# A change to a kernel

A Trainium2 kernel in Tile for eight cores. Each change is traced through the code before it is run; then its result is given, and at the end why.

## The inputs

From the reference program:

~~~python
D_MODEL = 2048
BATCH = 1
SEQ = 256
DEPTH = 1
CHUNK = 64
N_META = 16
D_MIX = D_MODEL
ATTN_WIDTH = D_MIX // 2
N_DIFF_HEADS = 8
DIFF_HEAD_DIM = ATTN_WIDTH // (2 * N_DIFF_HEADS)
V_HEAD_DIM = 2 * DIFF_HEAD_DIM
ROT_DIM = DIFF_HEAD_DIM // 4
ROPE_THETA = 500000.0
Q_BLOCK = 128
SSD_WIDTH = D_MIX - ATTN_WIDTH
SSD_HEAD_DIM = 64
N_SSD_HEADS = SSD_WIDTH // SSD_HEAD_DIM
N_SSD_GROUPS = 2
HEADS_PER_GROUP = N_SSD_HEADS // N_SSD_GROUPS
D_STATE = 128
CONV_WIDTH = 4
CONV_DIM = SSD_WIDTH + 2 * N_SSD_GROUPS * D_STATE
D_FF = 5632
EPS = 1e-6
IN_PROJ_DIM = 3 * ATTN_WIDTH + SSD_WIDTH + CONV_DIM + N_SSD_HEADS
kernel_name = "hymba_diffattn_ssd_macaron_block"
_first_inputs = setup_float32
~~~

The reference program's inputs, by name, type and shape, before any split over the cores:

~~~text
x: bfloat16 [1, 256, 2048]
meta_tokens: bfloat16 [16, 2048]
ffn1_norm: bfloat16 [1, 2048]
ffn1_w_gate: bfloat16 [1, 2048, 5632]
ffn1_w_up: bfloat16 [1, 2048, 5632]
ffn1_w_down: bfloat16 [1, 5632, 2048]
mix_norm: bfloat16 [1, 2048]
w_in: bfloat16 [1, 2048, 5648]
q_norm: bfloat16 [1, 64]
k_norm: bfloat16 [1, 64]
lambda_q1: bfloat16 [1, 64]
lambda_k1: bfloat16 [1, 64]
lambda_q2: bfloat16 [1, 64]
lambda_k2: bfloat16 [1, 64]
attn_out_norm: bfloat16 [1, 128]
conv_w: bfloat16 [1, 4, 1536]
conv_b: bfloat16 [1, 1536]
dt_bias: bfloat16 [1, 16]
a_log: bfloat16 [1, 16]
d_skip: bfloat16 [1, 16]
ssd_norm: bfloat16 [1, 1024]
w_out: bfloat16 [1, 2048, 2048]
ffn2_norm: bfloat16 [1, 2048]
ffn2_w_gate: bfloat16 [1, 2048, 5632]
ffn2_w_up: bfloat16 [1, 2048, 5632]
ffn2_w_down: bfloat16 [1, 5632, 2048]
~~~

## The kernel

This version passes the check below. Parts that the changes do not touch are left out, as marked.

~~~python
from contextlib import ExitStack
import numpy as np
import ml_dtypes
from concourse import mybir
import concourse.bass as bass
F32 = mybir.dt.float32
BF = mybir.dt.bfloat16
AF = mybir.ActivationFunctionType
OP = mybir.AluOpType
AX = mybir.AxisListType
RG = [list(range(8))]
T = 272
NM = 16
TS = (0, 16, 144)
OWN = ((0, 16), (16, 144), (144, 272))
FFC = 704
EPS = 1e-6
NEG = -1e30
def input_shard_spec():
    c = ("core_a", "core_b", "hbm")
    col = (None, None, c)
    return {
        "ffn1_w_gate": col, "ffn1_w_up": col, "ffn1_w_down": col,
        "ffn2_w_gate": col, "ffn2_w_up": col, "ffn2_w_down": col,
        "w_out": col,
    }
def _consts():
    bf = ml_dtypes.bfloat16
    ident = np.eye(128, dtype=np.float32)
    tri = np.triu(np.ones((128, 128), np.float32))
    ct = np.concatenate([tri, np.ones((128, 256), np.float32)], axis=1)
    negm = np.where(tri > 0, 0.0, NEG).astype(np.float32)
    blk = np.zeros((128, 128), np.float32)
    blk[:64, :64] = 1.0 / 64
    blk[64:, 64:] = 1.0 / 64
    perm = np.zeros((128, 128), np.float32)
    for b in (0, 64):
        for i in range(8):
            perm[b + 8 + i, b + i] = 1.0
            perm[b + i, b + 8 + i] = 1.0
    am = np.zeros((128, 64), np.float32)
    am[:64, :] = NEG
    big = np.concatenate([ident, ct, -negm, blk, perm, am], axis=1).astype(bf)
    inv = np.power(500000.0, -np.arange(0, 16, 2, dtype=np.float32) / 16)
    ang = np.arange(T, dtype=np.float32)[:, None] * inv[None, :]
    cos, sin = np.cos(ang).T, np.sin(ang).T
    C = np.ones((128, T), np.float32)
    S = np.zeros((128, T), np.float32)
    for b in (0, 64):
        C[b:b + 8] = cos
        C[b + 8:b + 16] = cos
        S[b:b + 8] = -sin
        S[b + 8:b + 16] = sin
    valid = np.ones((128, 8), np.float32)
    valid[16:, 0:2] = 0.0
    rope = np.concatenate([C, S, valid], axis=1).astype(np.float32)
    return big, rope
def kernel(tc, ins, outs):
    nc = tc.nc
    ET = mybir.EngineType
    with tc.manual_schedule(engines={ET.PE, ET.Activation, ET.Pool, ET.SP}):
        _body(tc, nc, ins, outs)
def _body(tc, nc, ins, outs):
    big_np, rope_np = _consts()
    big_d = nc.inline_tensor(big_np, name="cbig")
    rope_d = nc.inline_tensor(rope_np, name="crope")
    TT = nc.vector.tensor_tensor
    TSc = nc.vector.tensor_scalar
    STT = nc.vector.scalar_tensor_tensor
    mm = nc.tensor.matmul
    with tc.sbuf_pool(name="wp", bufs=3) as wp, tc.sbuf_pool(name="cp", bufs=1) as cp, \
            tc.psum_pool(name="pp", bufs=8) as pp:
        fstack, mstack = ExitStack(), ExitStack()
        fp = fstack.enter_context(tc.sbuf_pool(name="fp", bufs=1))
        def ps(dt=F32):
            return pp.tile([128, 512] if dt == F32 else [128, 1024], dt, tag="ps", name="ps")
        def sync_dep(inst, on):
            tc.add_manual_dep(inst.ins, on.ins.name, mybir.DependencyInfo(mybir.DependencyClass.Sync, mybir.DependencyReason.DATA),
                              reason="dma pacing")
        x = ins["x"][0]
        xv = x.rearrange("(a p) f -> p a f", p=128)
        win = cp.tile([128, 16, 7 * 128], BF, name="win")
        x_sb = win[:].rearrange("p k f -> p (k f)")[:, 0:4096].rearrange("p (a f) -> p a f", a=2)
        attall = cp.tile([128, 8, 256], BF, name="attall")
        ssdall = cp.tile([128, 8, 256], BF, name="ssdall")
        meta_sb = attall[0:16, :, :].rearrange("p r f -> p (r f)")
        junk = ssdall[:].rearrange("p r f -> p (r f)")
        big = cp.tile([128, big_np.shape[1]], BF, name="big")
        rows1 = cp.tile([16, 128], BF, name="rows1")
        meta2 = cp.tile([128, 256], BF, name="meta2")
        nc.scalar.dma_start(out=big[:, 0:128], in_=big_d[:, 0:128])
        nc.scalar.dma_start(out=rows1[:], in_=ins["ffn1_norm"][0].rearrange("(k f) -> k f", f=128))
        nc.scalar.dma_start(out=meta2[:], in_=ins["meta_tokens"].rearrange("t (g f) -> (t g) f", g=8))
        for hf in range(2):
            for a in range(2):
                nc.sync.dma_start(out=x_sb[:, a, hf * 1024:hf * 1024 + 1024], in_=xv[:, a, hf * 1024:hf * 1024 + 1024])
        ident = big[:, 0:128]
        ct = big[:, 128:512]
        posm = big[:, 512:640]
        blk = big[:, 640:768]
        perm = big[:, 768:896]
        am = big[:, 896:960]
        stream = []
        BUDGET = 3.7
        def wdma(out, in_, cost, after=None):
            d = nc.sync.dma_start(out=out, in_=in_)
            tot = cost
            for prev, c in reversed(stream):
                if tot + c > BUDGET:
                    sync_dep(d, prev)
                    break
                tot += c
            if after is not None:
                sync_dep(d, after)
            stream.append((d, cost))
        def wtile():
            return wp.tile([128, 16 * FFC], BF, tag="w", name="w")
        def gu_parts(names):
            tiles = [wtile() for _ in names]
            views = [t[:].rearrange("p (k f) -> p k f", k=16) for t in tiles]
            srcs = [ins[n][0].rearrange("(k p) f -> p k f", p=128) for n in names]
            return views, srcs
        def load_d(name, after=None):
            t = wtile()
            v = t[:].rearrange("p (k f) -> p k f", k=44)
            s = ins[name][0].rearrange("(r f) c -> r f c", r=8)
            for R in range(8):
                wdma(v[:, R * 5:R * 5 + 5, :], s[R, 0:640, :].rearrange("(j p) c -> p j c", p=128), 1.0, after if R == 0 else None)
            for h in range(2):
                wdma(v[h * 64:h * 64 + 64, 40:44, :], ins[name][0].rearrange("(s h f) c -> h f s c", h=2, s=4)[h, 640:704, :, :], 0.4)
            return v
        (g1, u1), gus = gu_parts(("ffn1_w_gate", "ffn1_w_up"))
        for lo, hi in ((0, 384), (384, 704)):
            for kg in range(0, 16, 4):
                for v, s in zip((g1, u1), gus):
                    wdma(v[:, kg:kg + 4, lo:hi], s[:, kg:kg + 4, lo:hi], 1.1)
        d1 = load_d("ffn1_w_down")
        rows = cp.tile([64, 128], BF, name="rows")
        nc.gpsimd.memset(rows[:], 0.0)
        pidg = nc.gpsimd.partition_id()
        grpg = pidg // 4
        nc.gpsimd.dma_start(out=meta_sb, in_=ins["meta_tokens"][:, :])
        nc.gpsimd.dma_start(out=big[:, 128:], in_=big_d[:, 128:])
        def row(i, n, src):
            nc.gpsimd.dma_start(out=rows[i:i + n, :], in_=src)
        cw = ins["conv_w"][0]
        cb = ins["conv_b"]
        xo = cp.tile([128, 2, 256], BF, name="xo")
        mo = cp.tile([16, 256], BF, name="mo")
        row(16, 2, ins["mix_norm"][0].rearrange("(k f) -> k f", f=128)[bass.ds(pidg * 2, 2), :])
        row(18, 2, ins["ffn2_norm"][0].rearrange("(k f) -> k f", f=128)[bass.ds(pidg * 2, 2), :])
        row(20, 1, ins["attn_out_norm"][:, :])
        row(21, 1, ins["ssd_norm"][:, bass.ds(pidg * 128, 128)])
        row(22, 4, cw[:, bass.ds(pidg * 128, 128)])
        row(26, 4, cw[:, bass.ds(grpg * 128 + 1024, 128)])
# ... lines 156 to 162 left out
        hv = cp.tile([128, 6], BF, name="hv")
# ... lines 164 to 166 left out
        lamv = cp.tile([128, 4, 64], BF, name="lamv")
# ... lines 168 to 171 left out
        onesb = cp.tile([128, 128], BF, name="onesb")
        nc.vector.memset(onesb[:], 1.0)
        onesf = cp.tile([128, 128], F32, name="onesf")
        nc.vector.memset(onesf[:], 1.0)
        epsc = cp.tile([128, 1], F32, name="epsc")
        nc.vector.memset(epsc[:], EPS)
        mhalf = cp.tile([128, 8], F32, name="mhalf")
        nc.vector.memset(mhalf[:], -0.5)
        warmt = cp.tile([128, 512], BF, name="warmt")
        nc.vector.memset(warmt[:], 0.0)
        def warm(n, cols=512):
            p = ps()
            for _ in range(n):
                mm(p[:, 0:cols], lhsT=onesb[:], rhs=warmt[:, 0:cols], start=True, stop=True)
        warm(8)
        ident32 = cp.tile([128, 128], F32, name="ident32")
# ... lines 188 to 191 left out
        wf1 = cp.tile([128, 16], F32, name="wf1")
        nc.vector.tensor_copy(out=wf1[:], in_=p[:, 0:16])
        xT = fp.tile([128, 16, T], BF, name="xT")
# ... lines 195 to 209 left out
        ss = cp.tile([128, 3], F32, name="ss")
# ... lines 211 to 214 left out
        def rstd_cols(ss_ap, n, width):
            v = cp.tile([128, 3], F32, tag="rs_v", name="rs_v", bufs=2)
            TSc(out=v[:, 0:n], in0=ss_ap, scalar1=1.0 / width, scalar2=EPS, op0=OP.mult, op1=OP.add)
            r = cp.tile([128, 3], F32, tag="rs_r", name="rs_r", bufs=2)
            nc.gpsimd.tensor_tensor(out=r[:, 0:n], in0=v[:, 0:n], in1=mhalf[:, 0:n], op=OP.pow)
            return r
        def bcast_rows(r, n, out_sb, owns):
            dg = cp.tile([128, 3, 128], F32, tag="dg", name="dg", bufs=2)
            TT(out=dg[:, 0:n, :], in0=ident32[:].unsqueeze(1).broadcast_to([128, n, 128]),
               in1=r[:, 0:n].unsqueeze(2).broadcast_to([128, n, 128]), op=OP.mult)
            p = ps()
            for i, (a, b) in enumerate(owns):
                mm(p[:, a:b], lhsT=onesf[:], rhs=dg[:, i, 0:b - a], start=True, stop=True)
            nc.vector.tensor_copy(out=out_sb, in_=p[:, 0:owns[-1][1]])
# ... lines 229 to 231 left out
        rope = cp.tile([128, rope_np.shape[1]], F32, name="rope")
        ctab, stab = rope[:, 0:T], rope[:, T:2 * T]
        valid = rope[:, 2 * T:2 * T + 6]
        wdt = cp.tile([128, 16, 2], BF, name="wdt")
        wv = ins["w_in"][0].rearrange("(r h p) f -> h p r f", p=128, h=2)
        winv = win[:].rearrange("p (r h) f -> p h r f", h=2)
        BX, BB, BC, BZ, BK, BQ, BV = range(7)
# ... lines 239 to 247 left out
        wout = cp.tile([128, 16, 256], BF, name="wout")
# ... lines 249 to 251 left out
        h0 = cp.tile([128, 2, T], F32, name="h0")
        colv = cp.tile([128, 64], F32, name="colv")
        def col(i):
            return colv[:, i:i + 1]
        dgc = cp.tile([128, 12, 128], BF, name="dgc")
        wpr = cp.tile([128, 2], F32, name="wpr")
        hvf = cp.tile([128, 6], F32, name="hvf")
        ls = cp.tile([128, 2], F32, name="ls")
        dsk = cp.tile([128, 1], F32, name="dsk")
        tabs = {BQ: cp.tile([128, 2, T], F32, name="tcsq"), BK: cp.tile([128, 2, T], F32, name="tcsk")}
        xr = {b: cp.tile([128, T + 3], BF, name="xr%d" % b) for b in (BX, BB, BC)}
        vtok = cp.tile([128, 3, 128], BF, name="vtok")
        xdt = cp.tile([128, 3, 2, 64], BF, name="xdt")
        def prep_pe():
            p = ps(BF)
            nc.tensor.transpose(p[:, 0:64], rows[:], ident[0:64, 0:64])
            nc.vector.tensor_copy(out=colv[:], in_=p[:, 0:64])
            p = ps(BF)
            pv = p[:, 0:2 * T].rearrange("p (a t) -> p a t", a=2)
            for i in range(2):
                sl = slice(i * 128, i * 128 + 128)
                nc.tensor.transpose(pv[:, i, 0:16], mo[:, sl], ident[0:16, 0:16])
                nc.tensor.transpose(pv[:, i, 16:144], xo[:, 0, sl], ident)
                nc.tensor.transpose(pv[:, i, 144:272], xo[:, 1, sl], ident)
            nc.vector.tensor_copy(out=h0[:], in_=pv)
            nc.vector.tensor_copy(out=wn[:], in_=colv[:, 37:39])
        wn = cp.tile([128, 2], BF, name="wn")
        aexp = cp.tile([128, 2], F32, name="aexp")
        sca = cp.tile([128, 4], F32, name="sca")
        def prep_pe2():
            p = ps()
            mm(p[:, 0:2], lhsT=perm, rhs=wn[:], start=True, stop=True)
            nc.vector.tensor_copy(out=wpr[:], in_=p[:, 0:2])
        def prep_lam():
            nc.vector.tensor_copy(out=hvf[:], in_=hv[:])
            lt = cp.tile([128, 2, 64], F32, name="lt")
            lv = lamv[:].rearrange("p (a b) d -> p a b d", b=2)
            TT(out=lt[:], in0=lv[:, :, 0, :], in1=lv[:, :, 1, :], op=OP.mult)
            nc.vector.tensor_reduce(out=ls[:], in_=lt[:], axis=AX.X, op=OP.add)
            nc.scalar.preload_act_table_set("natural_log_exp_and_others")
            nc.scalar.activation(out=aexp[:], in_=hvf[:, 2:4], func=AF.Exp)
            elam = cp.tile([128, 2], F32, name="elam")
            nc.scalar.activation(out=elam[:], in_=ls[:], func=AF.Exp)
            nlam = cp.tile([128, 1], F32, name="nlam")
            TT(out=nlam[:], in0=elam[:, 1:2], in1=elam[:, 0:1], op=OP.subtract)
            TSc(out=nlam[:], in0=nlam[:], scalar1=-0.2, scalar2=None, op0=OP.add)
            lab = cp.tile([128, 1], F32, name="lab")
            STT(out=lab[:], in0=nlam[:], scalar=-1.0, in1=nlam[:], op0=OP.mult, op1=OP.max)
            TSc(out=lab[:], in0=lab[:], scalar1=1.0, scalar2=None, op0=OP.max)
            nc.vector.reciprocal(out=sca[:, 0:1], in_=lab[:])
            TT(out=sca[:, 1:2], in0=sca[:, 0:1], in1=nlam[:], op=OP.mult)
            TSc(out=lab[:], in0=sca[:, 0:1], scalar1=sca[:, 0:1], scalar2=EPS, op0=OP.mult, op1=OP.mult)
            TSc(out=sca[:, 2:3], in0=lab[:], scalar1=1e-37, scalar2=None, op0=OP.max)
            TSc(out=lab[:], in0=sca[:, 0:1], scalar1=1.8446743e19, scalar2=None, op0=OP.mult)
            TT(out=sca[:, 3:4], in0=lab[:], in1=lab[:], op=OP.mult)
        def prep_rest():
            nc.vector.tensor_copy(out=dsk[0:64, :], in_=hvf[0:64, 4:5])
            nc.vector.tensor_copy(out=dsk[64:128, :], in_=hvf[64:128, 5:6])
            for i in range(12):
                TSc(out=dgc[:, i, :], in0=ident, scalar1=col(22 + i), scalar2=None, op0=OP.mult)
            for i, (b, sc) in enumerate(((BQ, 0.125), (BK, 1.0))):
                TSc(out=tabs[b][:, 0, :], in0=ctab, scalar1=col(37 + i), scalar2=sc, op0=OP.mult, op1=OP.mult)
                TSc(out=tabs[b][:, 1, :], in0=stab, scalar1=wpr[:, i:i + 1], scalar2=sc, op0=OP.mult, op1=OP.mult)
            for b in (BX, BB, BC):
                nc.vector.memset(xr[b][:, 0:3], 0.0)
            nc.vector.memset(vtok[:, 0, :], 0.0)
        def ffn_act(pg, pu, rbc, N, out, rows_=128):
            gs = cp.tile([128, T], F32, tag="gs", name="gs", bufs=2)
            us = cp.tile([128, T], F32, tag="us", name="us", bufs=2)
            sg = gs
            R = rows_
            TT(out=gs[0:R, 0:N], in0=pg, in1=rbc[0:R, :], op=OP.mult)
            nc.scalar.activation(out=sg[0:R, 0:N], in_=gs[0:R, 0:N], func=AF.Silu)
            TT(out=us[0:R, 0:N], in0=pu, in1=(rbc[64:128, :] if R == 64 else rbc), op=OP.mult)
            TT(out=out, in0=sg[0:R, 0:N], in1=us[0:R, 0:N], op=OP.mult)
        def bc(cc, sem, out, in_):
            return cc.remote_dma_broadcast_einops(out, in_, remote_sem=sem, repeat="R p f -> S p R f")
        def send_act(cc, j, N, act, aall, ahalf):
            if j < 5:
                bc(cc, cc.sems[j], aall[:, j, :, 0:N], act[:, j, 0:N])
            else:
                bc(cc, cc.sems[5], ahalf[0:64, 1:9, 0:N], act[0:64, 5, 0:N])
                bc(cc, cc.sems[6], ahalf[64:128, 0:8, 0:N], act[0:64, 5, 0:N])
        def wait_act(cc, N, aall, ahalf):
            for j in range(5):
                cc.wait_inc(cc.sems[j], 16, acquire=[aall[:, j, :, 0:N]])
            cc.wait_inc(cc.sems[5], 16, acquire=[ahalf[0:64, 1:9, 0:N]])
            cc.wait_inc(cc.sems[6], 16, acquire=[ahalf[64:128, 0:8, 0:N]])
        def kof(aall, ahalf):
            return [(R * 5 + j, aall[:, j, R, :]) for j in range(5) for R in range(8)] + \
                   [(40 + s, ahalf[:, 2 * s + 1, :]) for s in range(4)]
        hpay = [cp.tile([128, T], BF, name="hpay%d" % i) for i in range(2)]
        hall = [cp.tile([128, 8, T], BF, name="hall%d" % i) for i in range(2)]
        hst = cp.tile([1, T], F32, name="hst")
        hstall = cp.tile([8, T], F32, name="hstall")
        hsq = [cp.tile([128, T], BF, name="hsq%d" % i) for i in range(2)]
        def h_send(cc, sem, i, psum, half_w, base_w, scalar, base, h, N):
            last = STT(out=hpay[i][:, 0:N], in0=psum, scalar=half_w, in1=base_w, op0=OP.mult, op1=OP.add)
            bc(cc, sem, hall[i][:, :, 0:N], hpay[i][:, 0:N])
            STT(out=h, in0=psum, scalar=scalar, in1=base, op0=OP.mult, op1=OP.add)
            nc.scalar.activation(out=hsq[i][:, 0:N], in_=h, func=AF.Square)
            return last
        def st_send(cc, sem, sqs, N, st, stall):
            p = ps()
            for i, q in enumerate(sqs):
                mm(p[0:1, 0:N], lhsT=onesb[:, 0:1], rhs=q, start=(i == 0), stop=(i == len(sqs) - 1))
            nc.vector.tensor_copy(out=st[:, 0:N], in_=p[0:1, 0:N])
            cc.remote_dma_broadcast_einops(stall[:, 0:N], st[:, 0:N], remote_sem=sem, repeat="R p f -> S (R p) f")
        def st_rows(stall, N, width, out):
            p = ps()
            mm(p[:, 0:N], lhsT=onesf[0:8, :], rhs=stall[:, 0:N], start=True, stop=True)
            nc.scalar.activation(out=out, in_=p[:, 0:N], func=AF.Ln, scale=1.0 / width, bias=epsc[:])
            nc.scalar.activation(out=out, in_=out, func=AF.Exp, scale=-0.5)
            return p
        act = fp.tile([128, 6, T], BF, name="act")
        aall = fp.tile([128, 5, 8, T], BF, name="aall")
        ahalf = fp.tile([128, 9, T], BF, name="ahalf")
        sstall = cp.tile([8, 256], F32, name="sstall")
        sst = cp.tile([1, 256], F32, name="sst")
        wsc = cp.tile([128, 4], F32, name="wsc")
        h0w = cp.tile([128, 2, T], F32, name="h0w")
        rbc1 = cp.tile([128, T], F32, name="rbc1")
        h1 = cp.tile([128, 2, T], F32, name="h1")
        rbc2 = cp.tile([128, T], F32, name="rbc2")
        with tc.collective(replica_groups=RG, shared_outs=[aall[:], ahalf[:], hall[0][:], hall[1][:], hstall[:]], sems=10) as cc:
            pgu = [ps() for _ in range(6)]
            for kg in range(0, 16, 4):
                if kg == 12:
                    bcast_rows(r1, 3, rbc1[:], OWN)
                for j in range(3):
                    for i, w in enumerate((g1, u1)):
                        for k in range(kg, kg + 4):
                            mm(pgu[2 * j + i][:, 0:T], lhsT=w[:, k, j * 128:j * 128 + 128], rhs=xT[:, k, :],
                               start=(k == 0), stop=(k == 15))
            for j in range(3):
                ffn_act(pgu[2 * j][:, 0:T], pgu[2 * j + 1][:, 0:T], rbc1[:], T, act[:, j, :])
                send_act(cc, j, T, act, aall, ahalf)
            for j in range(3, 5):
                pg, pu = ps(), ps()
                for q, w in ((pg, g1), (pu, u1)):
                    for k in range(16):
                        mm(q[:, 0:T], lhsT=w[:, k, j * 128:j * 128 + 128], rhs=xT[:, k, :], start=(k == 0), stop=(k == 15))
                ffn_act(pg[:, 0:T], pu[:, 0:T], rbc1[:], T, act[:, j, :])
                send_act(cc, j, T, act, aall, ahalf)
                (prep_pe if j == 3 else prep_pe2)()
            pg = ps()
            for k in range(16):
                mm(pg[0:64, 0:T], lhsT=g1[:, k, 640:704], rhs=xT[:, k, :], start=(k == 0), stop=(k == 15))
                mm(pg[64:128, 0:T], lhsT=u1[:, k, 640:704], rhs=xT[:, k, :], start=(k == 0), stop=(k == 15))
            ffn_act(pg[0:64, 0:T], pg[64:128, 0:T], rbc1[:], T, act[0:64, 5, :], rows_=64)
            send_act(cc, 5, T, act, aall, ahalf)
            prep_lam()
            TSc(out=wsc[:, 0:2], in0=colv[:, 16:18], scalar1=0.5, scalar2=None, op0=OP.mult)
            for i in range(2):
                TSc(out=h0w[:, i, :], in0=h0[:, i, :], scalar1=col(16 + i), scalar2=None, op0=OP.mult)
            wait_act(cc, T, aall, ahalf)
            (g2, u2), gus = gu_parts(("ffn2_w_gate", "ffn2_w_up"))
            for half in range(2):
                for rg in range(0, 8, 2):
                    for v, s in zip((g2, u2), gus):
                        vv = v.rearrange("p (r h) f -> p h r f", h=2)
                        sv = s.rearrange("p (r h) f -> p h r f", h=2)
                        wdma(vv[:, half, rg:rg + 2, :], sv[:, half, rg:rg + 2, :], 1.1)
            kord = kof(aall, ahalf)
            for ot in range(2):
                pd = ps()
                for n, (wi, a) in enumerate(kord):
                    mm(pd[:, 0:T], lhsT=d1[:, wi, ot * 128:ot * 128 + 128], rhs=a, start=(n == 0), stop=(n == 43))
                h_send(cc, cc.sems[7 + ot], ot, pd[:, 0:T], wsc[:, ot:ot + 1], h0w[:, ot, :], 0.5, h0[:, ot, :], h1[:, ot, :], T)
                cc.wait_inc(cc.sems[7 + ot], 16, acquire=[hall[ot][:]])
            prep_rest()
            fstack.close()
            mp = mstack.enter_context(tc.sbuf_pool(name="mp", bufs=1, reuse_waits="tile"))
            tp = mp
            c0 = {b: (16 if b in (BQ, BZ) else 0) for b in range(7)}
            pin, pofs = {}, {}
            for b in (BX, BB, BC, BZ, BK, BV):
                pin[b], pofs[b] = ps(), 0
            pin[BQ], pofs[BQ] = pin[BZ], 256
            wid = {b: T - c0[b] for b in range(7)}
            def pv_(b):
                return pin[b][:, pofs[b]:pofs[b] + wid[b]]
            def w_blk(half, b):
                for R in range(8):
                    mm(pv_(b), lhsT=win[:, 2 * R + half, b * 128:b * 128 + 128], rhs=hall[half][:, R, c0[b]:T],
                       start=(half == 0 and R == 0 and b != BQ), stop=(half == 1 and R == 7), skip_group_check=(b in (BQ, BZ)))
            for b in (BX, BB, BC, BZ, BK, BQ, BV):
                w_blk(0, b)
                if b == BC:
                    st_send(cc, cc.sems[9], [q[:] for q in hsq], T, hst, hstall)
                    cc.wait_inc(cc.sems[9], 16, acquire=[hstall[:]])
        xc = {}
        with tc.collective(replica_groups=RG, shared_outs=[attall[:], ssdall[:], sstall[:]], sems=3) as cc:
            w_blk(1, BX)
            w_blk(1, BB)
            w_blk(1, BC)
            prow = st_rows(hstall, T, 2048, rbc2[:])
            for b in (BX, BB, BC):
                TT(out=xr[b][:, 3:], in0=pv_(b), in1=rbc2[:], op=OP.mult)
            pdt = ps()
            for c in range(3):
                for half in range(2):
                    for R in range(8):
                        mm(pdt[:, 2 * c:2 * c + 2], lhsT=hall[half][:, R, TS[c]:TS[c] + 128], rhs=wdt[:, 2 * R + half, :],
                           start=(half == 0 and R == 0), stop=(half == 1 and R == 7))
            w_blk(1, BZ)
            zs = tp.tile([128, 256], F32, name="zs")
            TT(out=zs[:], in0=pv_(BZ), in1=rbc2[:, 16:T], op=OP.mult)
            for c in range(3):
                mm(prow[:, 300 + c:301 + c], lhsT=rbc2[0:1, TS[c]:TS[c] + 128], rhs=onesf[0:1, 0:1], start=True, stop=True)
            rcol = tp.tile([128, 3], F32, name="rcol")
            nc.vector.tensor_copy(out=rcol[:], in_=prow[:, 300:303])
            dtr = tp.tile([128, 3, 2], F32, name="dtr")
# ... lines 465 to 467 left out
            dta = tp.tile([128, 6], F32, name="dta")
            STT(out=dta[:], in0=dtf, scalar=-1.0, in1=dtf, op0=OP.mult, op1=OP.max)
            dte = tp.tile([128, 6], F32, name="dte")
            nc.scalar.activation(out=dte[:], in_=dta[:], func=AF.Exp, scale=-1.0)
            dtl = tp.tile([128, 6], F32, name="dtl")
            nc.scalar.activation(out=dtl[:], in_=dte[:], func=AF.Ln, bias=1.0)
            nc.scalar.preload_act_table_set("silu_and_others")
            dtt = tp.tile([128, 6], F32, name="dtt")
            STT(out=dtt[:], in0=dtf, scalar=0.0, in1=dtl[:], op0=OP.max, op1=OP.add)
            dtm = tp.tile([128, 3, 2], F32, name="dtm")
            TT(out=dtm[:].rearrange("p a b -> p (a b)"), in0=dtt[:], in1=valid, op=OP.mult)
            da = tp.tile([128, 3, 2], F32, name="da")
            TT(out=da[:], in0=dtm[:], in1=aexp[:].unsqueeze(1).broadcast_to([128, 3, 2]), op=OP.mult)
            dhl = tp.tile([128, 2, 6], BF, name="dhl")
# ... lines 482 to 484 left out
            for i, b in enumerate((BX, BB, BC)):
# ... lines 486 to 488 left out
                xc[b] = tp.tile([128, T], BF, name="xc%d" % b)
                nc.scalar.activation(out=xc[b][:], in_=p[:, 0:T], func=AF.Silu, bias=col(34 + i))
            zg = tp.tile([128, 256], BF, name="zg")
# ... lines 492 to 501 left out
            acol = tp.tile([128, 6], F32, name="acol")
# ... lines 503 to 519 left out
            for b in (BK, BQ):
                a0 = c0[b]
                qs[b] = tp.tile([128, T], F32, name="qs%d" % b)
                TT(out=qs[b][:, a0:T], in0=pv_(b), in1=rbc2[:, a0:T], op=OP.mult)
                qb[b] = tp.tile([128, T], BF, name="qb%d" % b)
                nc.gpsimd.tensor_copy(out=qb[b][:, a0:T], in_=qs[b][:, a0:T])
                sq[b] = tp.tile([128, T], BF, name="sq%d" % b)
                nc.scalar.activation(out=sq[b][:, a0:T], in_=qs[b][:, a0:T], func=AF.Square)
                t1[b] = tp.tile([128, T], F32, name="t1%d" % b)
# ... lines 529 to 531 left out
            gt = tp.tile([128, 640], BF, name="gt")
# ... lines 533 to 547 left out
            vs = tp.tile([128, T], BF, name="vs")
# ... lines 549 to 554 left out
            mt = [tp.tile([128, 640], BF, name="mt%d" % h) for h in range(2)]
            dec = [tp.tile([128, 640], BF, name="dec%d" % h) for h in range(2)]
            def decays(h):
                for c, src, dst, w in ((0, 0, 0, 256), (1, 256, 256, 128), (1, 128, 384, 128), (2, 384, 512, 128)):
                    nc.scalar.activation(out=dec[h][:, dst:dst + w], in_=parow[h][:, src:src + w], func=AF.Exp, scale=-1.0,
                                         bias=acol[:, 2 * c + h:2 * c + h + 1])
                TT(out=mt[h][:], in0=dec[h][:], in1=gt[:], op=OP.mult)
            def norm_rope(b):
                a0 = c0[b]
                rq[b] = tp.tile([128, T], F32, name="rq%d" % b)
                nc.scalar.activation(out=rq[b][:, a0:T], in_=p1[b][:, a0:T], func=AF.Ln, bias=epsc[:])
                nc.scalar.activation(out=rq[b][:, a0:T], in_=rq[b][:, a0:T], func=AF.Exp, scale=-0.5)
                t2 = tp.tile([128, T], F32, tag="t2", name="t2", bufs=2)
                TT(out=t2[:, a0:T], in0=p2[b][:, a0:T], in1=tabs[b][:, 1, a0:T], op=OP.mult)
                TT(out=t1[b][:, a0:T], in0=t1[b][:, a0:T], in1=t2[:, a0:T], op=OP.add)
                qk[b] = tp.tile([128, T], BF, name="qk%d" % b)
                TT(out=qk[b][:, a0:T], in0=t1[b][:, a0:T], in1=rq[b][:, a0:T], op=OP.mult)
# ... lines 572 to 581 left out
            wT = tp.tile([128, 3, 256], BF, name="wT")
            wat, scs = {}, {}
            for qt in range(2):
                nk = 144 if qt == 0 else 272
                sc = [ps(), ps()]
                for s in range(2):
                    mm(sc[s][:, 0:nk], lhsT=qk[BQ][s * 64:s * 64 + 64, TS[qt + 1]:TS[qt + 1] + 128],
                       rhs=qk[BK][s * 64:s * 64 + 64, 0:nk], start=True, stop=False)
                for s in range(2):
                    mm(sc[s][:, nk - 64:nk], lhsT=ident, rhs=am, start=False, stop=True)
                scs[qt] = sc
            py = ps()
            offs_ = ((0, 0, 256), (256, 0, 256), (512, 128, 256))
            for h in range(2):
                for c, (o, a, b) in enumerate(offs_):
                    mm(py[h * 64:h * 64 + 64, a:b], lhsT=xdt[:, c, h, :], rhs=mt[h][:, o:o + b - a], start=(c == 0), stop=(c == 2),
                       skip_group_check=True)
            for qt in range(2):
                nk = 144 if qt == 0 else 272
                E, sm = [], []
                for s in range(2):
                    sc = scs[qt]
                    m = tp.tile([128, 1], F32, tag="mx", name="mx", bufs=4)
                    nc.vector.tensor_reduce(out=m[:], in_=sc[s][:, 0:nk], axis=AX.X, op=OP.max, negate=True)
                    e = tp.tile([128, T], F32, tag="E", name="E", bufs=4)
                    z = tp.tile([128, 1], F32, tag="sm", name="sm", bufs=4)
                    nc.scalar.activation(out=e[:, 0:nk], in_=sc[s][:, 0:nk], func=AF.Exp, bias=m[:], accum_out=z[:])
                    E.append(e)
                    sm.append(z)
                l = tp.tile([128, 2], F32, tag="l", name="l", bufs=2)
                for s in range(2):
                    nc.vector.reciprocal(out=l[:, s:s + 1], in_=sm[s][:])
                TT(out=l[:], in0=l[:], in1=sca[:, 0:2], op=OP.mult)
                e1 = E[1]
                TSc(out=e1[:, 0:nk], in0=E[1][:, 0:nk], scalar1=l[:, 1:2], scalar2=None, op0=OP.mult)
                w = tp.tile([128, T], BF, tag="wat", name="wat", bufs=2)
                STT(out=w[:, 0:nk], in0=E[0][:, 0:nk], scalar=l[:, 0:1], in1=e1[:, 0:nk], op0=OP.mult, op1=OP.add)
                wat[qt] = w
            yg = tp.tile([128, 256], F32, name="yg")
            STT(out=yg[:], in0=xc[BX][:, 16:T], scalar=dsk[:], in1=py[:, 0:256], op0=OP.mult, op1=OP.add)
            TT(out=yg[:], in0=yg[:], in1=zg[:], op=OP.mult)
            ssp = tp.tile([128, 256], BF, name="ssp")
            nc.scalar.activation(out=ssp[:], in_=yg[:], func=AF.Copy, scale=col(21))
            bc(cc, cc.sems[0], ssdall[:], ssp[:])
            ysq = tp.tile([128, 256], BF, name="ysq")
            nc.scalar.activation(out=ysq[:], in_=yg[:], func=AF.Square)
            os_ = tp.tile([128, 2], F32, name="os")
            ob = tp.tile([128, 2, 128], BF, name="ob")
            oj = tp.tile([128, 128], F32, name="oj")
            for qt in range(2):
                p = ps(BF)
                pv = p[:, 0:384].rearrange("p (a t) -> p a t", a=3)
                nkt = 2 + qt
                for c in range(nkt):
                    nc.tensor.transpose(pv[:, c, :], wat[qt][:, TS[c]:TS[c] + 128], ident)
                nc.vector.tensor_copy(out=wT[:, 0:nkt, qt * 128:qt * 128 + 128], in_=pv[:, 0:nkt, :])
                if qt == 0:
                    st_send(cc, cc.sems[1], [ysq[:]], 256, sst, sstall)
                po = ps()
# ... lines 641 to 644 left out
            ov = tp.tile([128, 2], F32, name="ov")
            TSc(out=ov[:], in0=os_[:], scalar1=1.0 / 128, scalar2=sca[:, 2:3], op0=OP.mult, op1=OP.add)
            orr = tp.tile([128, 2], F32, name="orr")
            nc.gpsimd.tensor_tensor(out=orr[:], in0=ov[:], in1=mhalf[:, 0:2], op=OP.pow)
            gk = tp.tile([128, 2], F32, name="gk")
            TSc(out=gk[:], in0=os_[:], scalar1=sca[:, 3:4], scalar2=None, op0=OP.is_le)
            atp = tp.tile([128, 256], BF, name="atp")
            pt = ps()
            for qt in range(2):
                dgo = tp.tile([128, 128], BF, tag="dgo", name="dgo", bufs=2)
# ... lines 655 to 657 left out
            bc(cc, cc.sems[2], attall[:], atp[:])
            cc.wait_inc(cc.sems[0], 16, acquire=[ssdall[:]])
            cc.wait_inc(cc.sems[1], 16, acquire=[sstall[:]])
            cc.wait_inc(cc.sems[2], 16, acquire=[attall[:]])
        rbc3 = cp.tile([128, 256], F32, name="rbc3")
        rbc4 = cp.tile([128, 256], F32, name="rbc4")
        psd = [ps(), ps()]
        pat = [ps(), ps()]
        h2 = cp.tile([128, 2, 256], F32, name="h2")
        pb = [ps() for _ in range(4)]
        def acc(j, i):
            n = 2 * j + i
            return pb[n // 2][:, (n % 2) * 256:(n % 2) * 256 + 256]
        def gu_pass(half, j):
            for i, w in enumerate((g2, u2)):
                for R in range(8):
                    k = 2 * R + half
                    mm(acc(j, i), lhsT=w[:, k, j * 128:j * 128 + 128], rhs=hall[half][:, R, 0:256],
                       start=(half == 0 and R == 0 and i == 0), stop=(half == 1 and R == 7 and i == 1), skip_group_check=True)
        def gu_half(half):
            for R in range(8):
                k = 2 * R + half
                for i, w in enumerate((g2, u2)):
                    mm(pb[5][i * 64:i * 64 + 64, 0:256], lhsT=w[:, k, 640:704], rhs=hall[half][:, R, 0:256],
                       start=(half == 0 and R == 0), stop=(half == 1 and R == 7))
        with tc.collective(replica_groups=RG, shared_outs=[hall[0][:], hall[1][:], hstall[:]], sems=3) as cc:
# ... lines 684 to 687 left out
            tr = mp.tile([128, 2, 256], F32, name="tr")
            trw = mp.tile([128, 2, 256], F32, name="trw")
# ... lines 690 to 693 left out
            for ot in range(2):
                for R in range(8):
                    mm(pat[ot][:, 0:256], lhsT=wout[:, R, ot * 128:ot * 128 + 128], rhs=attall[:, R, :], start=(R == 0), stop=(R == 7))
                sent = h_send(cc, cc.sems[ot], ot, pat[ot][:, 0:256], col(18 + ot), trw[:, ot, :], 1.0, tr[:, ot, :], h2[:, ot, :], 256)
                cc.wait_inc(cc.sems[ot], 16, acquire=[hall[ot][:, :, 0:256]])
            d2 = load_d("ffn2_w_down", after=sent)
            mstack.close()
            f2 = fstack.enter_context(tc.sbuf_pool(name="f2", bufs=1, reuse_waits="tile"))
            act = f2.tile([128, 6, T], BF, name="act2")
            aall = f2.tile([128, 5, 8, T], BF, name="aall2")
            ahalf = f2.tile([128, 9, T], BF, name="ahalf2")
            fino = f2.tile([128, 2, 256], BF, name="fino")
            fin = f2.tile([128, 2, 8, 256], BF, name="fin")
# ... lines 707 to 709 left out
            st_send(cc, cc.sems[2], [q[:, 0:256] for q in hsq], 256, hst, hstall)
            cc.wait_inc(cc.sems[2], 16, acquire=[hstall[:, 0:256]])
            for j in range(2, 5):
                gu_pass(0, j)
# ... lines 714 to 716 left out
        with tc.collective(replica_groups=RG, shared_outs=[aall[:], ahalf[:], fin[:]], sems=9) as cc:
# ... lines 718 to 720 left out
            for j in range(5):
                gu_pass(1, j)
                ffn_act(acc(j, 0), acc(j, 1), rbc4[:], 256, act[:, j, 0:256])
                send_act(cc, j, 256, act, aall, ahalf)
            wait_act(cc, 256, aall, ahalf)
            h2t = f2.tile([128, 2, 256], F32, name="h2t")
            for a in range(2):
# ... lines 728 to 734 left out
            for a in range(2):
# ... lines 736 to 739 left out
                bc(cc, cc.sems[7 + a], fin[:, a, :, :], fino[:, a, :])
                cc.wait_inc(cc.sems[7 + a], 16, acquire=[fin[:, a, :, :]])
                nc.sync.dma_start(out=outv[:, a, :], in_=fin[:, a, :, :].rearrange("p r f -> p (r f)"))
        fstack.close()
~~~

## The check

Each version is built for the chip and then run in the instruction-level simulator with its race detector on. The run must end, and the outputs must be finite and agree with the reference within bounds. A version can fail by a data race, a semaphore race, a deadlock, NaN or inf, wrong values, a read of memory that it has not written, or a refusal by the build. The simulator fills memory that was never written with NaN and refuses most reads of bytes that still belong to an earlier tile. Tile gives a tile its slot at its first write; tiles of one tag take their slots in the order in which the code first writes them, while other ready work may be reordered; a deadlock over slots is found when the kernel is built.

## Change 1, to the kernel above

~~~diff
--- before.py
+++ after.py
@@ -20,7 +20,7 @@
     c = ("core_a", "core_b", "hbm")
     col = (None, None, c)
     return {
-        "ffn1_w_gate": col, "ffn1_w_up": col, "ffn1_w_down": col,
+        "ffn1_w_gate": col, "ffn1_w_up": col, "ffn1_w_down": (None, c, None),
         "ffn2_w_gate": col, "ffn2_w_up": col, "ffn2_w_down": col,
         "w_out": col,
     }
@@ -58,7 +58,7 @@
 def kernel(tc, ins, outs):
     nc = tc.nc
     ET = mybir.EngineType
-    with tc.manual_schedule(engines={ET.PE, ET.Activation, ET.Pool, ET.SP}):
+    with tc.manual_schedule(engines={ET.PE, ET.Activation, ET.Pool, ET.SP, ET.DVE}):
         _body(tc, nc, ins, outs)
 def _body(tc, nc, ins, outs):
     big_np, rope_np = _consts()
@@ -101,7 +101,7 @@
         perm = big[:, 768:896]
         am = big[:, 896:960]
         stream = []
-        BUDGET = 3.7
+        BUDGET = 3.1
         def wdma(out, in_, cost, after=None):
             d = nc.sync.dma_start(out=out, in_=in_)
             tot = cost
@@ -134,7 +134,15 @@
             for kg in range(0, 16, 4):
                 for v, s in zip((g1, u1), gus):
                     wdma(v[:, kg:kg + 4, lo:hi], s[:, kg:kg + 4, lo:hi], 1.1)
-        d1 = load_d("ffn1_w_down")
+        d1 = wtile()
+        d1v = d1[:, 0:10240].rearrange("p (j f) -> p j f", j=5)
+        d1h = d1[:, 10240:11264]
+        dsrc = ins["ffn1_w_down"][0]
+        for j in range(5):
+            for hf in range(2):
+                wdma(d1v[:, j, hf * 1024:hf * 1024 + 1024], dsrc[j * 128:j * 128 + 128, hf * 1024:hf * 1024 + 1024], 0.75)
+        for hf in range(2):
+            wdma(d1h[hf * 64:hf * 64 + 64, :], dsrc[640:704, hf * 1024:hf * 1024 + 1024], 0.4)
         rows = cp.tile([64, 128], BF, name="rows")
         nc.gpsimd.memset(rows[:], 0.0)
         pidg = nc.gpsimd.partition_id()
@@ -309,13 +317,14 @@
             nc.vector.tensor_copy(out=dsk[64:128, :], in_=hvf[64:128, 5:6])
             for i in range(12):
                 TSc(out=dgc[:, i, :], in0=ident, scalar1=col(22 + i), scalar2=None, op0=OP.mult)
+            for b in (BX, BB, BC):
+                nc.vector.memset(xr[b][:, 0:3], 0.0)
+            nc.vector.memset(vtok[:, 0, :], 0.0)
+        def prep_tabs():
             for i, (b, sc) in enumerate(((BQ, 0.125), (BK, 1.0))):
                 TSc(out=tabs[b][:, 0, :], in0=ctab, scalar1=col(37 + i), scalar2=sc, op0=OP.mult, op1=OP.mult)
                 TSc(out=tabs[b][:, 1, :], in0=stab, scalar1=wpr[:, i:i + 1], scalar2=sc, op0=OP.mult, op1=OP.mult)
-            for b in (BX, BB, BC):
-                nc.vector.memset(xr[b][:, 0:3], 0.0)
-            nc.vector.memset(vtok[:, 0, :], 0.0)
-        def ffn_act(pg, pu, rbc, N, out, rows_=128):
+        def ffn_act(pg, pu, rbc, N, out, rows_=128, out2=None):
             gs = cp.tile([128, T], F32, tag="gs", name="gs", bufs=2)
             us = cp.tile([128, T], F32, tag="us", name="us", bufs=2)
             sg = gs
@@ -324,6 +333,8 @@
             nc.scalar.activation(out=sg[0:R, 0:N], in_=gs[0:R, 0:N], func=AF.Silu)
             TT(out=us[0:R, 0:N], in0=pu, in1=(rbc[64:128, :] if R == 64 else rbc), op=OP.mult)
             TT(out=out, in0=sg[0:R, 0:N], in1=us[0:R, 0:N], op=OP.mult)
+            if out2 is not None:
+                TT(out=out2, in0=sg[0:R, 0:N], in1=us[0:R, 0:N], op=OP.mult)
         def bc(cc, sem, out, in_):
             return cc.remote_dma_broadcast_einops(out, in_, remote_sem=sem, repeat="R p f -> S p R f")
         def send_act(cc, j, N, act, aall, ahalf):
@@ -364,8 +375,8 @@
             nc.scalar.activation(out=out, in_=out, func=AF.Exp, scale=-0.5)
             return p
         act = fp.tile([128, 6, T], BF, name="act")
-        aall = fp.tile([128, 5, 8, T], BF, name="aall")
-        ahalf = fp.tile([128, 9, T], BF, name="ahalf")
+        part = [fp.tile([128, 8, T], BF, name="part%d" % i) for i in range(2)]
+        parr = [fp.tile([128, 8, T], BF, name="parr%d" % i) for i in range(2)]
         sstall = cp.tile([8, 256], F32, name="sstall")
         sst = cp.tile([1, 256], F32, name="sst")
         wsc = cp.tile([128, 4], F32, name="wsc")
@@ -373,7 +384,7 @@
         rbc1 = cp.tile([128, T], F32, name="rbc1")
         h1 = cp.tile([128, 2, T], F32, name="h1")
         rbc2 = cp.tile([128, T], F32, name="rbc2")
-        with tc.collective(replica_groups=RG, shared_outs=[aall[:], ahalf[:], hall[0][:], hall[1][:], hstall[:]], sems=10) as cc:
+        with tc.collective(replica_groups=RG, shared_outs=[parr[0][:], parr[1][:], hall[0][:], hall[1][:], hstall[:]], sems=5) as cc:
             pgu = [ps() for _ in range(6)]
             for kg in range(0, 16, 4):
                 if kg == 12:
@@ -385,26 +396,22 @@
                                start=(k == 0), stop=(k == 15))
             for j in range(3):
                 ffn_act(pgu[2 * j][:, 0:T], pgu[2 * j + 1][:, 0:T], rbc1[:], T, act[:, j, :])
-                send_act(cc, j, T, act, aall, ahalf)
             for j in range(3, 5):
                 pg, pu = ps(), ps()
                 for q, w in ((pg, g1), (pu, u1)):
                     for k in range(16):
                         mm(q[:, 0:T], lhsT=w[:, k, j * 128:j * 128 + 128], rhs=xT[:, k, :], start=(k == 0), stop=(k == 15))
                 ffn_act(pg[:, 0:T], pu[:, 0:T], rbc1[:], T, act[:, j, :])
-                send_act(cc, j, T, act, aall, ahalf)
-                (prep_pe if j == 3 else prep_pe2)()
+                if j == 3:
+                    prep_pe()
+                    prep_rest()
+                else:
+                    prep_pe2()
             pg = ps()
             for k in range(16):
                 mm(pg[0:64, 0:T], lhsT=g1[:, k, 640:704], rhs=xT[:, k, :], start=(k == 0), stop=(k == 15))
                 mm(pg[64:128, 0:T], lhsT=u1[:, k, 640:704], rhs=xT[:, k, :], start=(k == 0), stop=(k == 15))
-            ffn_act(pg[0:64, 0:T], pg[64:128, 0:T], rbc1[:], T, act[0:64, 5, :], rows_=64)
-            send_act(cc, 5, T, act, aall, ahalf)
-            prep_lam()
-            TSc(out=wsc[:, 0:2], in0=colv[:, 16:18], scalar1=0.5, scalar2=None, op0=OP.mult)
-            for i in range(2):
-                TSc(out=h0w[:, i, :], in0=h0[:, i, :], scalar1=col(16 + i), scalar2=None, op0=OP.mult)
-            wait_act(cc, T, aall, ahalf)
+            ffn_act(pg[0:64, 0:T], pg[64:128, 0:T], rbc1[:], T, act[0:64, 5, :], rows_=64, out2=act[64:128, 5, :])
             (g2, u2), gus = gu_parts(("ffn2_w_gate", "ffn2_w_up"))
             for half in range(2):
                 for rg in range(0, 8, 2):
@@ -412,14 +419,44 @@
                         vv = v.rearrange("p (r h) f -> p h r f", h=2)
                         sv = s.rearrange("p (r h) f -> p h r f", h=2)
                         wdma(vv[:, half, rg:rg + 2, :], sv[:, half, rg:rg + 2, :], 1.1)
-            kord = kof(aall, ahalf)
-            for ot in range(2):
+            def main(t):
+                p = ps()
+                for j in range(5):
+                    mm(p[:, 0:T], lhsT=d1v[:, j, t * 128:t * 128 + 128], rhs=act[:, j, :], start=(j == 0), stop=False)
+                return p
+            def tails(t, pair):
+                for i in range(2):
+                    mm(pair[i][:, 0:T], lhsT=d1h[i * 64:i * 64 + 64, t * 128:t * 128 + 128], rhs=act[i * 64:i * 64 + 64, 5, :],
+                       start=False, stop=True)
+                ch, d = t % 2, t // 2
+                nc.vector.tensor_copy(out=part[ch][:, d, :], in_=pair[0][:, 0:T])
+                nc.scalar.activation(out=part[ch][:, d + 4, :], in_=pair[1][:, 0:T], func=AF.Copy)
+            def a2a(ch):
+                cc.remote_dma_broadcast_einops(parr[ch][:], part[ch][:], remote_sem=cc.sems[ch], rearrange="R p S f -> S p R f")
+                cc.wait_inc(cc.sems[ch], 16, acquire=[parr[ch][:]])
+            def total(ch):
                 pd = ps()
-                for n, (wi, a) in enumerate(kord):
-                    mm(pd[:, 0:T], lhsT=d1[:, wi, ot * 128:ot * 128 + 128], rhs=a, start=(n == 0), stop=(n == 43))
-                h_send(cc, cc.sems[7 + ot], ot, pd[:, 0:T], wsc[:, ot:ot + 1], h0w[:, ot, :], 0.5, h0[:, ot, :], h1[:, ot, :], T)
-                cc.wait_inc(cc.sems[7 + ot], 16, acquire=[hall[ot][:]])
-            prep_rest()
+                for R in range(8):
+                    mm(pd[:, 0:T], lhsT=ident, rhs=parr[ch][:, R, :], start=(R == 0), stop=(R == 7))
+                h_send(cc, cc.sems[2 + ch], ch, pd[:, 0:T], wsc[:, ch:ch + 1], h0w[:, ch, :], 0.5, h0[:, ch, :], h1[:, ch, :], T)
+                cc.wait_inc(cc.sems[2 + ch], 16, acquire=[hall[ch][:]])
+            first = [main(0), main(8)]
+            second = [main(2), main(10)]
+            tails(0, first)
+            tails(2, second)
+            prep_lam()
+            TSc(out=wsc[:, 0:2], in0=colv[:, 16:18], scalar1=0.5, scalar2=None, op0=OP.mult)
+            for i in range(2):
+                TSc(out=h0w[:, i, :], in0=h0[:, i, :], scalar1=col(16 + i), scalar2=None, op0=OP.mult)
+            for t in (4, 6):
+                tails(t, [main(t), main(t + 8)])
+            a2a(0)
+            for t in (1, 3, 5):
+                tails(t, [main(t), main(t + 8)])
+            total(0)
+            tails(7, [main(7), main(15)])
+            a2a(1)
+            prep_tabs()
             fstack.close()
             mp = mstack.enter_context(tc.sbuf_pool(name="mp", bufs=1, reuse_waits="tile"))
             tp = mp
@@ -436,10 +473,12 @@
                     mm(pv_(b), lhsT=win[:, 2 * R + half, b * 128:b * 128 + 128], rhs=hall[half][:, R, c0[b]:T],
                        start=(half == 0 and R == 0 and b != BQ), stop=(half == 1 and R == 7), skip_group_check=(b in (BQ, BZ)))
             for b in (BX, BB, BC, BZ, BK, BQ, BV):
+                if b == BB:
+                    total(1)
                 w_blk(0, b)
-                if b == BC:
-                    st_send(cc, cc.sems[9], [q[:] for q in hsq], T, hst, hstall)
-                    cc.wait_inc(cc.sems[9], 16, acquire=[hstall[:]])
+                if b == BK:
+                    st_send(cc, cc.sems[4], [q[:] for q in hsq], T, hst, hstall)
+                    cc.wait_inc(cc.sems[4], 16, acquire=[hstall[:]])
         xc = {}
         with tc.collective(replica_groups=RG, shared_outs=[attall[:], ssdall[:], sstall[:]], sems=3) as cc:
             w_blk(1, BX)
@@ -596,29 +635,30 @@
                 for c, (o, a, b) in enumerate(offs_):
                     mm(py[h * 64:h * 64 + 64, a:b], lhsT=xdt[:, c, h, :], rhs=mt[h][:, o:o + b - a], start=(c == 0), stop=(c == 2),
                        skip_group_check=True)
+            mx, E, sm = {}, {}, {}
             for qt in range(2):
                 nk = 144 if qt == 0 else 272
-                E, sm = [], []
                 for s in range(2):
-                    sc = scs[qt]
-                    m = tp.tile([128, 1], F32, tag="mx", name="mx", bufs=4)
-                    nc.vector.tensor_reduce(out=m[:], in_=sc[s][:, 0:nk], axis=AX.X, op=OP.max, negate=True)
-                    e = tp.tile([128, T], F32, tag="E", name="E", bufs=4)
-                    z = tp.tile([128, 1], F32, tag="sm", name="sm", bufs=4)
-                    nc.scalar.activation(out=e[:, 0:nk], in_=sc[s][:, 0:nk], func=AF.Exp, bias=m[:], accum_out=z[:])
-                    E.append(e)
-                    sm.append(z)
+                    mx[qt, s] = tp.tile([128, 1], F32, name="mx%d%d" % (qt, s))
+                    nc.vector.tensor_reduce(out=mx[qt, s][:], in_=scs[qt][s][:, 0:nk], axis=AX.X, op=OP.max, negate=True)
+                    E[qt, s] = tp.tile([128, T], F32, name="E%d%d" % (qt, s))
+                    sm[qt, s] = tp.tile([128, 1], F32, name="sm%d%d" % (qt, s))
+                    nc.scalar.activation(out=E[qt, s][:, 0:nk], in_=scs[qt][s][:, 0:nk], func=AF.Exp, bias=mx[qt, s][:],
+                                         accum_out=sm[qt, s][:])
+            def weights(qt):
+                nk = 144 if qt == 0 else 272
                 l = tp.tile([128, 2], F32, tag="l", name="l", bufs=2)
                 for s in range(2):
-                    nc.vector.reciprocal(out=l[:, s:s + 1], in_=sm[s][:])
+                    nc.vector.reciprocal(out=l[:, s:s + 1], in_=sm[qt, s][:])
                 TT(out=l[:], in0=l[:], in1=sca[:, 0:2], op=OP.mult)
-                e1 = E[1]
-                TSc(out=e1[:, 0:nk], in0=E[1][:, 0:nk], scalar1=l[:, 1:2], scalar2=None, op0=OP.mult)
+                TSc(out=E[qt, 1][:, 0:nk], in0=E[qt, 1][:, 0:nk], scalar1=l[:, 1:2], scalar2=None, op0=OP.mult)
                 w = tp.tile([128, T], BF, tag="wat", name="wat", bufs=2)
-                STT(out=w[:, 0:nk], in0=E[0][:, 0:nk], scalar=l[:, 0:1], in1=e1[:, 0:nk], op0=OP.mult, op1=OP.add)
+                STT(out=w[:, 0:nk], in0=E[qt, 0][:, 0:nk], scalar=l[:, 0:1], in1=E[qt, 1][:, 0:nk], op0=OP.mult, op1=OP.add)
                 wat[qt] = w
+            weights(0)
             yg = tp.tile([128, 256], F32, name="yg")
             STT(out=yg[:], in0=xc[BX][:, 16:T], scalar=dsk[:], in1=py[:, 0:256], op0=OP.mult, op1=OP.add)
+            weights(1)
             TT(out=yg[:], in0=yg[:], in1=zg[:], op=OP.mult)
             ssp = tp.tile([128, 256], BF, name="ssp")
             nc.scalar.activation(out=ssp[:], in_=yg[:], func=AF.Copy, scale=col(21))
~~~

### Trace

1. The hunks, in order.
   - `input_shard_spec`: `ffn1_w_down` is split over rows (704 x 2048 per core).
   - `kernel`: DVE joins the manually scheduled engines.
   - `BUDGET` 3.7 becomes 3.1 (DMA pacing edges).
   - `d1` becomes one raw `wtile()` with views `d1v` and `d1h`, filled by 12 DMAs.
   - `prep_rest` loses its table lines to a new `prep_tabs`; its memsets move up.
   - `ffn_act` gains `out2`.
   - `part`, `parr` replace the first `aall`, `ahalf`; the first collective has `sems=5`.
   - FFN1 drops `send_act` and `wait_act`; `prep_rest` is called at j == 3, and `prep_lam` moves after `tails(2, second)`.
   - New `main`, `tails`, `a2a`, `total`; `total(1)` sits before `w_blk(0, BB)`; `st_send` moves to BK on `cc.sems[4]`.
   - The softmax loop uses `mx`, `E`, `sm` dictionaries and `weights(qt)`.

2. Sharding and `d1`. Do the rows match the activations? The gate and up columns of a core are 704 FF channels, and the down shard is the same 704 rows. `d1v` is 5 x 2048 = 10240 elements, `d1h` 1024, total 11264 = 16 x 704, exactly the tile. Row block j = 4 reads rows 512 to 639, and the last two DMAs read 640 to 703. Columns 0 to 1023 of those rows lie on partitions 0 to 63 and columns 1024 to 2047 on 64 to 127. The shapes fit.

3. `main` and `tails`. For t = 0, `main(0)` reads columns 0 to 127 and `main(8)` columns 1024 to 1151. `tails` with i = 1 reads `d1h[64:128, 0:128]`, which is columns 1024 to 1151, so the pair agrees. For t = 7 the columns are 896 to 1023 and 1920 to 2047. The first matmul has `start=(j == 0)`, the rest add, and the tail has `stop=True`. `part[ch][:, d, :]` with `ch, d = t % 2, t // 2` is filled for d = 0..3, and `d + 4` for 4..7: t = 0, 2, 4, 6 fill all of `part[0]` before `a2a(0)`; t = 1, 3, 5, 7 fill `part[1]` before `a2a(1)`.

4. `out2=act[64:128, 5, :]`. Is the operand legal? Both inputs start at partition 0 in SBUF, the same quadrant, as the Trainium skill's VectorE page asks of two SBUF inputs, and the output names 64 partitions through dim 0. The bytes are written before `tails` reads `act[64:128, 5, :]`. K = 64 at partition 64 is a legal row tile, and the two tails of a pair go to different PSUM tiles, so the two row tiles do not meet in one bank.

5. PSUM slots. At `second` four tiles are open: `main(0)`, `main(8)`, `main(2)`, `main(10)`. `tails` frees them by one DVE copy and one ScalarE copy. Later pairs need two. In the projection loop the first writes are BX, `pd` of `total(1)`, BB, BC, BZ, BK, the `st_send` tile, BV; `pd` ends with `h_send`. Pins are six, `prow` and `pdt` make eight. The count fits `bufs=8`.

6. Semaphores. `a2a` uses 0 and 1, `h_send` 2 and 3, `st_send` 4; `sems=5` covers them, one wait of 16 each. `rearrange="R p S f -> S p R f"` sends slot S of rank R to slot R of rank S, which is what `total` sums over R with `ident`. Nothing shared is found here.

7. The moved preparation. Who writes what `prep_rest` reads? It now runs at j == 3, right after `prep_pe()`. `col(22 + i)` reads `colv`, written in `prep_pe` by `nc.vector.tensor_copy(out=colv[:], in_=p[:, 0:64])`, so `dgc` closes. `tabs` needs `wpr`, written in `prep_pe2`, and `prep_tabs()` runs long after it, so that closes as well.

8. The first two lines of `prep_rest` remain: `nc.vector.tensor_copy(out=dsk[0:64, :], in_=hvf[0:64, 4:5])` and `nc.vector.tensor_copy(out=dsk[64:128, :], in_=hvf[64:128, 5:6])`. Who writes `hvf`? The writer is `nc.vector.tensor_copy(out=hvf[:], in_=hv[:])`, the first line of `prep_lam`. Before the change `prep_lam()` came ahead of `prep_rest()`. After it, `prep_rest()` is called inside `for j in range(3, 5)` at j == 3, while `prep_lam()` comes after `tails(0, first)` and `tails(2, second)`. Could a left-out line write `hvf` earlier? The tile is made at `hvf = cp.tile([128, 6], F32, name="hvf")`, and every line from there to the call at j == 3 is printed; no other line writes it.

9. Could scheduling rescue the order? Dependencies follow the traced order, so a read traced ahead of the write makes the write wait for the read, not the reverse. DVE is also now in the manually scheduled set, so both stay in program order on that engine. The tile has no slot or data at its first read. If the read runs, `dsk` holds unwritten bytes, and `STT(out=yg[:], in0=xc[BX][:, 16:T], scalar=dsk[:], ...)` carries them into the SSD output.

10. Remaining places. `parr[1]` is from `fp`, yet `total(1)` reads it after `fstack.close()`. Releases depend on all accessors, and `mp` opens with `reuse_waits="tile"`; whether a read after the close is accepted stays open, and it is traced later than step 8. `part` plus `parr` take 4 x 4352 = 17408 bytes, less than the 26656 of the removed pair. In the softmax, `weights(0)` and `weights(1)` follow all four `Exp`, and `wat`, with two buffers, serves both.

11. Weighing. The `hvf` read is certain on every schedule and, in a run, is met before the read of `parr[1]`. The likeliest first report is a read of memory that nothing has written; NaN further on would be only its consequence, and a refusal by the build over the same read is a lesser possibility.

Verdict before the run: it reads memory that it has not written, or goes out of bounds (chance of passing: 3 in 100).

### Result

The version read memory that it had not written, or went out of bounds.

~~~text
concourse.bass_interp.WorkerFailure: Worker process crashed during simulation: 1 (exit code 1), 2 (exit code 1), 3 (exit code 1), 4 (exit code 1), 5 (exit code 1), 6 (exit code 1), 7 (exit code 1), 8 (exit code 1)
Worker 1 raised RuntimeError: Attempt to read data for sbuf tensor hvf_323 (id: 38) accessed memory that's uninitialized
(The other workers' errors are in this exception's `raised`, and on stderr.)
~~~

## Trying a fix

Step 8 of the trace found this fault. The message names tile `hvf_323`, uninitialized at its first read, and worker 1 raised it: the `dsk` copies in `prep_rest`, now called at j == 3, come before the write in `prep_lam`. A repair must trace both copies after that write, so they move directly behind it.

~~~diff
--- before.py
+++ after.py
@@ -293,4 +293,6 @@
         def prep_lam():
             nc.vector.tensor_copy(out=hvf[:], in_=hv[:])
+            nc.vector.tensor_copy(out=dsk[0:64, :], in_=hvf[0:64, 4:5])
+            nc.vector.tensor_copy(out=dsk[64:128, :], in_=hvf[64:128, 5:6])
             lt = cp.tile([128, 2, 64], F32, name="lt")
             lv = lamv[:].rearrange("p (a b) d -> p a b d", b=2)
@@ -314,6 +316,4 @@
             TT(out=sca[:, 3:4], in0=lab[:], in1=lab[:], op=OP.mult)
         def prep_rest():
-            nc.vector.tensor_copy(out=dsk[0:64, :], in_=hvf[0:64, 4:5])
-            nc.vector.tensor_copy(out=dsk[64:128, :], in_=hvf[64:128, 5:6])
             for i in range(12):
                 TSc(out=dgc[:, i, :], in0=ident, scalar1=col(22 + i), scalar2=None, op0=OP.mult)
~~~

Both reads of `hvf` now follow its write, and `dsk` is filled long before `yg` reads it. No tile, semaphore or PSUM slot is added. The rest of `prep_rest` needs `colv`, which `prep_pe` writes first. The main risk is a fault hidden behind this one: `total(1)` reads `parr[1]` after `fstack.close()`. The build accepted that read, but the run stopped before testing its data, so a pass is likelier than not. Chance of passing: 77 in 100.

The patched version passed the check.

The run confirms that the early read of `hvf` was the only fault that the check met; the patched version was not run on a chip. The patch cures the fault: the two `dsk` copies now take written data. It gives up only their early place at `j == 3`; the rest of `prep_rest` stays there. The head of `prep_tabs` would serve as well, since it is called after `prep_lam` and before `yg` reads `dsk`.

## Why change 1 failed

The rule comes from the check: a version can fail by a read of memory that it has not written, as it does here on `hvf`. Before the change the order of two calls protected these lines: `prep_lam()` ran ahead of the down projection and `prep_rest()` behind it, so nothing inside `prep_rest` had to secure its own input.

A chip would be harmed too, though this was not run: `dsk` would take whatever SBUF held, and `STT(out=yg[:], in0=xc[BX][:, 16:T], scalar=dsk[:], ...)` multiplies the SSD skip term by it.

The trace in hindsight. The verdict before the run was right, and step 8 decided it by naming the sole writer and the two call sites. Step 9's "The tile has no slot or data at its first read" holds for the order of the build, where the slot comes at the first write; in the run, the message reports a simulated read of an sbuf tensor, so the build had given it a place, and only the data was missing. Its claim that DVE keeps program order rests on what `manual_schedule` means, which no printed line states. Recounted, 4 x 4352 = 17408 and 21760 + 4896 = 26656 bytes stand.

Step 10 left open the read of `parr[1]` after `fstack.close()`. The patched version still has it and passes, so build and simulator accept it. Step 11's lesser possibility of a build refusal is also settled: the failure came during simulation.

To carry over. When a preparation helper is called earlier, list each tile it reads and find that tile's first writer, including one inside another helper whose call stays behind or moves later.
